# A change to a kernel

A Trainium2 kernel in Tile. Each change is traced through the code before it is run; then its result is given, and at the end why.

## The inputs

From the reference program:

~~~python
D_MODEL = 1024
BATCH = 1
SEQ = 2048
DEPTH = 1
RET_HEADS = 4
RET_DK = 64
RET_DV = 128
RET_CHUNK = 128
RET_ROPE_BASE = 10000.0
SWA_HEADS = 8
SWA_KV_HEADS = 2
SWA_HEAD_DIM = 64
SWA_GROUP = SWA_HEADS // SWA_KV_HEADS
WINDOW = 128
SWA_BLOCK = WINDOW
NUM_BUCKETS = 32
MAX_DISTANCE = 128
RET_QK = RET_HEADS * RET_DK
RET_V = RET_HEADS * RET_DV
SWA_Q = SWA_HEADS * SWA_HEAD_DIM
SWA_KV = SWA_KV_HEADS * SWA_HEAD_DIM
D_MIX = RET_V + SWA_Q
SPLIT_SIZES = (RET_QK, RET_QK, RET_V, RET_V, SWA_Q, SWA_KV, SWA_KV, SWA_Q)
D_IN = sum(SPLIT_SIZES)
NORM_EPS = 1e-6
GN_EPS = 1e-5
NEG_INF = -1e30
kernel_name = "hybrid_retention_swa_sink_layer"
_drawn_inputs = setup_inputs
def setup_inputs(seed: int = 0) -> dict:
    key = jax.random.key(seed)
    ks = jax.random.split(key, 9)
    f32 = jnp.float32
    x = jax.random.normal(ks[0], (BATCH, SEQ, D_MODEL), f32)
    norm_w = 1.0 + 0.02 * jax.random.normal(ks[1], (D_MODEL,), f32)
    w_in = jax.random.normal(ks[2], (D_MODEL, D_IN), f32) * D_MODEL ** -0.5
    ret_norm_w = 1.0 + 0.02 * jax.random.normal(ks[3], (RET_V,), f32)
    q_norm_w = 1.0 + 0.02 * jax.random.normal(ks[4], (SWA_HEAD_DIM,), f32)
    k_norm_w = 1.0 + 0.02 * jax.random.normal(ks[5], (SWA_HEAD_DIM,), f32)
    sinks = 0.5 * jax.random.normal(ks[6], (SWA_HEADS,), f32)
    rel_bias = 0.1 * jax.random.normal(ks[7], (NUM_BUCKETS, SWA_HEADS), f32)
    w_out = jax.random.normal(ks[8], (D_MIX, D_MODEL), f32) * D_MIX ** -0.5
    return {"x": x, "norm_w": norm_w, "w_in": w_in, "ret_norm_w": ret_norm_w,
            "q_norm_w": q_norm_w, "k_norm_w": k_norm_w, "sinks": sinks,
            "rel_bias": rel_bias, "w_out": w_out}
def setup_inputs(seed=0):
    import zlib
    import numpy as np
    out = dict(_drawn_inputs(seed))
    spreads = {}
    factors = {'norm_w': 3.249,
     'ret_norm_w': 7.665,
     'q_norm_w': 8.0,
     'k_norm_w': 8.0,
     'sinks': 8.0,
     'rel_bias': 8.0}
    for name, (base, spread) in spreads.items():
        noise = np.random.default_rng([zlib.crc32(name.encode()), seed]).standard_normal(out[name].shape)
        drawn = base * np.exp(spread * noise) if base else spread * noise
        out[name] = __import__('jax').numpy.asarray(drawn.astype(out[name].dtype))
    for name, factor in factors.items():
        out[name] = (out[name] * factor).astype(out[name].dtype)
    return out
~~~

## The kernel

This version passes the check below. Parts that the changes do not touch are left out, as marked.

~~~python
import bisect
import itertools
import numpy as np
import concourse.bass as bass
import concourse.tile as tile
from concourse import mybir
from concourse._compat import with_exitstack
from concourse.masks import make_identity
F32 = mybir.dt.float32
F32R = mybir.dt.float32r
I32 = mybir.dt.int32
U16 = mybir.dt.uint16
AF = mybir.ActivationFunctionType
ALU = mybir.AluOpType
PSUM = bass.MemoryType.PSUM
DRAM = bass.MemoryType.DRAM
S, D = 2048, 1024
P = 128
NCH = S // P
NP = NCH // 2
HALF = P // 2
KT = D // P
RH, RDK, RDV = 4, 64, 128
AH, KVH, HD = 8, 2, 64
GRP = AH // KVH
NEG = -1e30
NORM_EPS = 1e-6
GN_EPS = 1e-5
RSQRT_MAGIC = 1597463007.0
FIRST_PAIRS = 2
NORMED = 4
BASED = 4
SUMMED = 4
CAP = {"k": 90, "lg": 4, "pT": 2, "vn": 1, "bank": 8}
WIDE = {"k": 512, "lg": 640, "pT": 1280, "vn": 1152}
SMALL, COUNTS = 3, {"ms": 1, "rxt": 1, "rqk0t": 1, "rqk1t": 1, "state": 4, "sT": 2}
SHARE = {"x": 11, "raw": 92, "acc": 58, "wr": 28, "wh": 19, "att": 17, "ret": 35, "rin": 87, "gate": 25, "mix": 53, "norm": 14, "res": 7, "turned": 18, "vn": 3, "first": 5, "block": 3, "rest": 6}
AHEAD_OF = {"x": 5.0, "wh": 8.0}
AHEAD, SPARE, SPARED = 14.5, 5, ("raw", "wr")
STEPS = ((1, 2), (6,), (5,), (7, 4), (3,))
class Turns:
    def __init__(self, many):
        groups = [range(p, min(p + many, NP)) for p in range(0, NP, many)]
        self.all = [(m, p) for step in STEPS for group in groups for m in step for p in group]
        self.at = {mp: i for i, mp in enumerate(self.all)}
        self.first = {m: min(self.at[m, p] for p in range(NP)) for m in range(1, 8)}
FOURS, THREES, TWOS = Turns(4), Turns(3), Turns(2)
OPENING = 4
SEM = 0.06
WARM = 4
BACKLOG = 1.5
LATE = 0.7
CUTS = {"quarters": 1, "eighths": 2, "columns": 3, "bands": 4}
ENDS = {}
CHANGE, LESSER = 0.2, 0.13
PIECE, FIRST, ASKED, LONG, MORE = 256, 193, 320, 5.5, 1.0125
LATER, CROWD, MOST, SOONER = 2.0, 0.25, 2, 22.0
SETTLED, INSIDE = 0.8, 0.3
def change(a, b):
    return 0.0 if a == b else LESSER if 0 < a < 3 and 0 < b < 3 else CHANGE
class Buf:
    def __init__(self, tag=None, shape=None, dtype=F32, name="", share=None, ap=None):
        self.tag, self.shape, self.dtype, self.name, self.share = tag, shape, dtype, name, share
        self.ap, self.left, self.end, self.slot = ap, 0, 0.0, None
        self.writer, self.readers = None, []
    def __call__(self):
        return self.ap
class Part(Buf):
    def __init__(self, whole, of):
        super().__init__()
        self.whole, self.of = whole, of
    def __call__(self):
        return self.of(self.whole())
class Op:
    __slots__ = ("cost", "go", "bufs", "new", "due", "after", "left", "ready", "n", "end", "seen", "set", "label", "by", "many")
class Program:
    def __init__(self, alloc, engines):
        self.ops, self.alloc, self.engines = [], alloc, engines
    def op(self, cost, go, r=(), w=(), due=0.0, table=None, label="", also=(), many=0):
        o = Op()
        o.cost, o.go, o.due, o.after, o.set, o.label, o.many = cost, go, due + SHIFT.get(label, 0.0), [], table, label, many * MORE
        o.n, o.left, o.ready, o.end, o.seen, o.by = len(self.ops), 0, 0.0, 0.0, 0.0, None
        deps = set()
        for b in r:
            if b.writer is not None:
                deps.add(b.writer)
        for b in w:
            if b.writer is not None:
                deps.add(b.writer)
            deps.update(b.readers)
        for b in r:
            b.readers.append(o)
        for b in w:
            b.writer, b.readers = o, []
        o.bufs = list(dict.fromkeys((*r, *w, *also)))
        for b in o.bufs:
            b.left += 1
        o.new = [b for b in (*w, *also) if b.ap is None and b.tag]
        for d in deps:
            if d is not o:
                d.after.append(o)
                o.left += 1
        self.ops.append(o)
        return o
    def emit(self):
        engines = self.engines
        avail = {e: [] for e in engines}
        free = dict.fromkeys(engines, 0.0)
        port, table, bus, cut = 0.0, None, 0.0, 0
        cap = dict(CAP)
        slots = {t: [(0.0, i) for i in range(n)] for t, n in cap.items()}
        used = dict.fromkeys(SHARE, 0)
        count = len(self.ops)
        place, border, asked = 0.0, FIRST, {}
        def late(o, s, occ):
            b, wait = border, 0.0
            while b <= place + o.many:
                a = b - ASKED
                at = s + (a - place) / o.many * occ if a >= place else asked.get(b, -LONG)
                wait = max(wait, at + LONG - s - (b - place) / o.many * occ)
                b += PIECE
            return wait
        def offer(o):
            for e in o.cost:
                bisect.insort(avail[e], (o.due, o.n, o))
# ... lines 126 to 128 left out
        done, now = 0, 0.0
        while done < count:
# ... lines 131 to 195 left out
            for b in o.new:
                if b.ap is None:
                    b.slot = slots[b.tag].pop(0)[1]
                    if b.share:
                        used[b.share] += 1
                    b.ap = self.alloc(b)
            if e == "Q":
                occ, lat, more = o.cost[e]
                bus = max(bus, s) + occ
                free[e] = max(s + more, bus - BACKLOG)
                o.end = bus + lat
            else:
                if wait:
                    s = s - 2.0 + wait
                if e == "A" and o.set:
                    table = o.set
                free[e] = s + occ
                o.end = s + lat
                if shared:
                    port = s + occ
                if e == "T":
                    s = max(free_before, o.ready, room) if o.set else s
                    s += change(cut, CUTS.get(o.set, 0))
                    cut = ENDS.get(o.set, CUTS.get(o.set, 0))
                    s += late(o, s, occ)
                    while border <= place + o.many:
                        border += PIECE
                    a = border - ASKED
                    while a <= place + o.many:
                        asked[a + ASKED] = s + max(a - place, 0) / max(o.many, 1) * occ if a >= place else asked.get(a + ASKED, s)
                        a += PIECE
                    place += o.many
                    free[e] = s + occ
                    o.end = s + lat
            o.seen = free[e]
            if e == "T" and o.set is None:
                now = max(now, o.due)
            o.go(engines[e])
            done += 1
            if LOG is not None:
                LOG.append((e, s, free[e], o))
            for b in o.bufs:
                b.left -= 1
                b.end = max(b.end, o.end)
                if not b.left and b.tag:
                    bisect.insort(slots[b.tag], (b.end + SEM, b.slot))
                    if b.share:
                        used[b.share] -= 1
            for d in o.after:
                d.left -= 1
                same = len(d.cost) == 1 and e in d.cost and e in ("T", "A", "Q") and not o.label.startswith("load")
                t = o.seen if same and e != "Q" else o.end + SEM
                if e == "Q" and now > 0:
                    t += LATE
                if t > d.ready:
                    d.ready, d.by = t, o
                if not d.left:
                    offer(d)
        self.time = max(free.values())
    def stuck(self, avail, used, slots):
        lines = [f"no operation can go: {used} { {t: len(f) for t, f in slots.items()} }"]
        for e, found in avail.items():
            for due, _, o in found[:4]:
                lines.append(f"{e} {due:.1f} {o.label} needs {[(b.name, b.share) for b in o.new if b.ap is None]}")
        raise RuntimeError("\n".join(lines))
LOG = None
SHIFT = {"store ": -1, "square qk": -0.25, "step": -0.5, "normalise": 0.5, "lo x": -0.5, "add res": 0.5, "hi w": -0.25, "turn by dma": 0.5}
TURN = (1.9635, 2.7, 1.35)
HELD = {"sums": ((3, 1), (3, 7), (5, 2), (5, 3), (5, 4), (5, 5), (6, 4), (6, 6), (6, 7)), "ro": (2, 4, 8, 9, 10, 15), "q": (1, 3, 7, 9, 13), "gates": (5,), "so": (8, 9, 12, 14, 15)}
TURNED = {"q": range(NCH), "qk": range(NCH), "gated": (0, 1, 6, 8, 15)}
EARLIER_Q, EARLIER_K = 3.0, 3.5
SCALED = (-7.0, 3.9)
def dve(n, two=False, lat=0.08):
    return (0.067 + n / 960, 0.067 + n / 960 + lat, two)
def act(n, more=0.0):
    return (0.094 + n / 1200 + more, 0.2 + n / 1200 + more, False)
def pool(n, two=True):
    return (0.05 + n * (2.34e-3 if two else 1.08e-3), 0.13 + n * (2.34e-3 if two else 1.08e-3), True)
def both(n):
    return {"V": dve(n, True)}
def small(n=1):
    return {"V": (0.09 * n, 0.17 * n, True)}
def f32r(n, count):
    t = count * (n / 2400 + 0.0135)
    return {"T": (t, t + 0.2, False)}
def f32(n, count):
    t = count * (n / 600 + 0.01)
    return {"T": (t, t + 0.25, False)}
def turns(count):
    t = 0.104 * count - 0.062
    return {"T": (t, t + 0.25, False)}
def dma(kb, issue=0.45):
    return {"Q": (0.0315 + kb / 320.95, 2.6, issue)}
VALUES = {"T": (2.46, 2.66, False)}
class Order:
    def __init__(self, tc):
        self.tc, self.last = tc, None
    def put(self, ins):
        if self.last is not None:
            self.tc.add_manual_dep(
                ins.ins,
                self.last.ins.name,
                mybir.DependencyInfo(mybir.DependencyClass.NoSync, mybir.DependencyReason.DATA),
                reason="order of the program",
            )
        self.last = ins
        return ins
class Engine:
    def __init__(self, order, engine):
        self.order, self.engine = order, engine
    def __getattr__(self, name):
        op = getattr(self.engine, name)
        return lambda *a, **k: self.order.put(op(*a, **k))
@with_exitstack
def layer(ctx, tc, xt, xfirst, xtok, nw, w_in, w_rn, qkw, sinks, biasg, rope, decays, dmask, gpow, w_out, out):
    nc = tc.nc
    order = Order(tc)
    V, G, A, Q, T = (Engine(order, e) for e in (nc.vector, nc.gpsimd, nc.scalar, nc.sync, nc.tensor))
    const = ctx.enter_context(tc.tile_pool(name="const", bufs=1))
    sbuf = ctx.enter_context(tc.tile_pool(name="pool", bufs=1))
    little = ctx.enter_context(tc.tile_pool(name="small", bufs=1))
    psum = ctx.enter_context(tc.tile_pool(name="psum", bufs=1, space=PSUM))
    dram = ctx.enter_context(tc.tile_pool(name="dram", bufs=1, space=DRAM))
    def alloc(b):
        tag = f"{b.tag}{b.slot}"
        if b.tag == "bank":
            return psum.tile([P, 512], F32, tag=tag, name=b.name)
        if b.tag in WIDE:
            return sbuf.tile([P, WIDE[b.tag]], b.dtype, tag=tag, name=b.name)
        return little.tile(b.shape, F32, tag=tag, name=b.name)
    prog = Program(alloc, {"V": V, "G": G, "A": A, "Q": Q, "T": T})
    op = prog.op
    def kb(name, share, dtype=F32):
        return Buf("k", None, dtype, name, share)
    def hb(name):
        return sb(name, [P, 256])
    def wide(name, share=None):
        return Buf(name, None, F32, name, share)
    def sb(name, shape):
        return Buf(name, shape, F32, name)
    def ps(share="rest", name="m"):
        return Buf("bank", None, F32, name, share)
    def fixed(shape, name, dtype=F32):
        return Buf(name=name, ap=const.tile(shape, dtype, name=name))
    def scratch(shape, name, n, dtype=F32):
        t = dram.tile([n, *shape], dtype, name=name)
        return [Buf(name=name, ap=t[i]) for i in range(n)]
    def given(ap):
        return Buf(ap=ap)
    BESIDE = {"A": (0.4, 3.5, False)}
    def load(b, src, due, kbytes=256, to=lambda t: t, cost=None, also=(), of=lambda t: t):
        op(
            cost or dma(kbytes), lambda e: e.dma_start(to(b()), of(src())), [src], [b], due, label=f"load {b.name}",
            also=also,
        )
    def store(dst, b, due, kbytes=256, of=lambda t: t):
        op(dma(kbytes), lambda e: e.dma_start(dst(), of(b())), [b], [dst], due, label=f"store {b.name}")
    def turn_by_dma(t, to, planes, due, of=None, also=()):
        apart = kb("apart", "turned")
        op(
# ... lines 356 to 371 left out
    def f(t):
        return t.bitcast(F32)
    ident = fixed([P, P], "ident")
    nw_sb = fixed([P, KT], "nw_sb")
    wr = fixed([P, 4], "wr")
# ... lines 377 to 394 left out
    akv_rows = dram.tile([(NCH + 1) * P, 512], F32, name="aq1_dram")
# ... lines 396 to 402 left out
    def rsqrt(eng, y, x, n, due, yb, xb, tag, cost=None):
# ... lines 404 to 412 left out
        for _ in range(3):
# ... lines 414 to 426 left out
            for go, r, w in steps:
                op(c, go, r, w, due, label="rsqrt")
    def split(raw, n, due, share, name, scale=None):
        hi, lo = kb(name, share, F32R), kb(name, share, F32R)
        if scale is None:
# ... lines 432 to 455 left out
    def combine(a, b, alu, n, due, place=None, share=None, name="", scale=None):
# ... lines 457 to 472 left out
    def weights(src, c0, n, scale, base, seq):
        W = {m: [None] * 4 for m in range(1, 8)}
        at = {m: base + seq.first[m] for m in W}
        col, cols = scale
        def raw(q, i, due):
            t = kb("w", "wr")
            k, c = 4 * (q // 2) + i, c0 + q % 2 * n
            load(
                t, given(src[k * P : (k + 1) * P, c : c + n]), due - 3, n // 2, lambda t: t[:, :n],
            )
            return t
        def by(k):
            return (col, k) if k < cols else None
        def part(m, i, t, scale=None):
            W[m][i] = split(t, n, at[m] - 1.5 + 0.1 * i, "wh", "w", scale)
# ... lines 488 to 518 left out
        return W
    def blocks(src, base, seq, keep):
        B, held = {}, {}
        for m, p in seq.all:
            due = base + seq.at[m, p]
            if m in (1, 2):
                late = keep and m == 1 and p < OPENING
                held[m, p] = src(p, m - 1, base + seq.first[6] - 8 + 1.4 * p if late else due - 3)
                if late:
                    continue
            elif m == 6:
                soon = base + seq.first[6] - 4 + 1.4 * p
                a11, a21, a22 = held[1, p], src(p, 2, soon - 4), src(p, 3, soon - 4)
                s1 = held[5, p] = combine(a21, a22, ALU.add, 512, soon, None, "raw", "x")
                s2 = held[6, p] = combine(s1, a11, ALU.subtract, 512, soon, None, "raw", "x")
                held[7, p] = combine(a11, a21, ALU.subtract, 512, due + 2, a21)
                held[3, p] = combine(held[2, p], s2, ALU.subtract, 512, due + 2, held[2, p])
                held[4, p] = a22
                if keep:
                    for i, k in enumerate((5, 6, 7, 3)):
                        if (k, p) in HELD["sums"]:
                            sums[k, p] = held[k, p]
                        else:
                            store(keep[i][p], held[k, p], base + seq.at[k, p] + 1)
            B[m, p] = split(held[m, p], 512, due - 0.6, "x", "x")
        return B
    sums = {}
    def kept_blocks(base, seq):
        B = {}
        of = {
            1: lambda p: x_in(2 * p, 0), 2: lambda p: x_in(2 * p, 1), 4: lambda p: x_in(2 * p + 1, 1),
            5: lambda p: s_dram[0][p], 6: lambda p: s_dram[1][p], 7: lambda p: s_dram[2][p], 3: lambda p: s_dram[3][p],
        }
        for m, p in seq.all:
            due = base + seq.at[m, p]
            t = sums.get((m, p))
            if t is None:
                t = kb("x", "raw")
                load(t, of[m](p), due - 2.5)
            B[m, p] = split(t, 512, due - 0.6, "x", "x")
        return B
    def x_in(c, half):
        return given(xt[c, :, half * 512 : half * 512 + 512])
    def x_quarter(p, q, due):
        t = kb("x", "raw")
        load(t, x_in(2 * p + q // 2, q % 2), due)
        return t
    def opening():
        made = []
        for k in range(KT // 2):
            t, hi, lo = kb("x", "raw"), kb("x", "x", F32R), kb("x", "x", F32R)
            load(t, given(xfirst[k]), -4.95 + 0.1 * k)
            parts = []
            for i in range(2):
                c, due = slice(i * 256, (i + 1) * 256), -2.0 + 0.1 * k + 0.01 * i
                h, l = (Part(t, lambda t, c=c: t[:, c]) for t in (hi, lo))
                op(
                    {"A": act(256), "V": dve(256)} if k == 0 else {"A": act(256)},
                    lambda e, t=t, h=h, c=c: e.activation(h(), t()[:, c], AF.Copy) if e is A else e.tensor_copy(h(), t()[:, c]),
                    [t], [h], due, label="hi x", also=(hi, lo),
                )
                op(
                    both(256), lambda e, t=t, h=h, l=l, c=c: e.tensor_tensor(l(), t()[:, c], f(h()), ALU.subtract),
                    [t, h], [l], due, label="lo x", also=(hi, lo),
                )
                parts.append((h, l))
            made.append((hi, lo, parts))
        return made
    turn = Buf(name="turn", ap=())
    def products(B, W, n, base, seq, sink, plus=None, opening=None):
        s, u, t, bank = {}, {}, {}, {}
        def passes(m, acc, xh, xl, cols, k, d, goes_on, parts, which):
            wh, wl = W[m][k]
            def go(e):
                for i in which:
                    a, b = ((xh, wh), (xh, wl), (xl, wh))[i]
                    e.matmul(
                        acc()[:, :n], a()[:, cols], b()[:, :n], start=(not goes_on and k == i == 0),
                        stop=(k == 3 and i == 2), skip_group_check=goes_on,
                    )
            pairs = ((parts[0], wh), (parts[0], wl), (parts[1], wh))
            reads = list(dict.fromkeys(b for i in which for b in pairs[i]))
            op(f32r(n, len(which)), go, reads, [acc, turn], d, label=f"product {m}", also=(xh, xl, wh, wl),
               many=2 * len(which))
        for m, p in seq.all:
            d = base + seq.at[m, p]
            goes_on = m in (2, 4)
            if plus and (m, p) == seq.all[-1]:
                last_product(B[m, p], W[m], d, t[p], p)
                break
            if not goes_on:
                bank[p] = ps("first" if opening else "block", "acc")
            acc = bank[p]
            if m > 1 or p >= OPENING or not opening:
                xh, xl = B[m, p]
                for k in range(4):
                    passes(m, acc, xh, xl, slice(k * P, (k + 1) * P), k, d, goes_on, (xh, xl), (0, 1, 2))
            elif p == OPENING - 1:
                for k, (xh, xl, parts) in enumerate(opening):
                    for which in ((0,), (1,), (2,)) if k < 3 else ((0, 1, 2),):
                        for q in range(OPENING):
                            due = (OPENING * k + q) / 4
                            passes(m, bank[q], xh, xl, slice(q * P, (q + 1) * P), k, due, False, parts[q // 2], which)
            def copy(dst, acc=acc, due=d - 3):
                op(
                    {"A": act(n)}, lambda e: e.activation(dst()[:, :n], acc()[:, :n], AF.Copy),
                    [acc], [dst], due, label="copy " + dst.name,
                )
                return dst
            def add(dst, a, acc=acc, due=d - 3):
                op(
                    {"V": dve(n)}, lambda e: e.tensor_tensor(dst()[:, :n], acc()[:, :n], a()[:, :n], ALU.add),
                    [acc, a], [dst], due, label="add " + dst.name,
                )
                return dst
            def more(dst, a, due):
                op(both(n), lambda e: e.tensor_tensor(dst(), dst(), a(), ALU.add), [dst, a], [dst], due, label="more")
                return dst
            if m == 1:
                if not opening or p >= OPENING:
                    s[p] = copy(kb("s", "acc"))
                elif p == OPENING - 1:
                    for q in range(OPENING):
                        s[q] = copy(kb("s", "acc"), bank[q], 2.6 + q)
            elif m == 2:
                r = plus(p, 0, 0, d) if plus else None
                sink(p, 0, 0, add(r, r) if plus else copy(kb("c", "acc")), d)
            elif m == 6:
                u[p] = add(s[p], s[p])
            elif m == 5:
                t[p] = add(kb("t", "acc"), u[p])
                if plus:
                    more(u[p], plus(p, 1, 0, d + 10), d + 10)
            elif m == 7:
                r = add(kb("r", "acc"), t[p])
                if plus:
                    r = more(plus(p, 1, 1, d), r, d + 1)
                    more(t[p], plus(p, 0, 1, base + seq.at[3, p] - 3), base + seq.at[3, p] - 3)
                sink(p, 1, 1, r, d)
            elif m == 4:
                sink(p, 1, 0, add(u[p], u[p]), d)
            else:
                sink(p, 0, 1, add(t[p], t[p]), d)
    def last_product(x, w, d, t, p):
        xh, xl = x
        for c in (slice(0, 384), slice(384, 512)):
            acc, n = ps("block", "acc"), c.stop - c.start
            for k in range(4):
                wh, wl = w[k]
                def go(e, acc=acc, c=c, n=n, wh=wh, wl=wl, k=k):
                    for j, (a, b) in enumerate(((xh, wh), (xh, wl), (xl, wh))):
                        e.matmul(
                            acc()[:, :n], a()[:, k * P : (k + 1) * P], b()[:, c], start=(k == j == 0),
                            stop=(k == 3 and j == 2),
                        )
                op(f32r(n, 3), go, [xh, xl, wh, wl], [acc, turn], d, label="product 3", many=6)
            r = Part(t, lambda t, c=c: t[:, c])
            op(
                {"V": dve(n)}, lambda e, r=r, acc=acc, n=n: e.tensor_tensor(r(), acc()[:, :n], r(), ALU.add), [acc, t], [r],
                d - 3, label="add t", also=(t,),
            )
            store(given(out[2 * p + 1, :, 512 + c.start : 512 + c.stop]), r, d + 1, n // 2)
    def spill(to, n):
        def sink(p, row, col, b, due):
            store(to[col][2 * p + row], b, due + 4, n // 2, lambda t: t[:, :n])
        return sink
    def norms(base, step):
        for c in range(NCH):
            for j in range(2):
                t, q = kb("xk", "norm"), ssq[c // NP]
                load(t, given(xtok[c, :, j * 512 : (j + 1) * 512]), base + step * c - 1)
                op(
                    {"A": act(512, 0.1)},
                    lambda e, t=t, q=q, c=c, j=j: e.activation(
                        t(), t(), AF.Square, accum_out=q()[:, c % NP, j : j + 1]
                    ),
                    [t], [t, q], base + step * c, label="square x",
                )
        due = base + step * NCH
        ms = sb("ms", [P, NCH])
        for i in range(2):
            h = slice(i * NP, (i + 1) * NP)
            op(
                small(), lambda e, i=i, h=h: e.tensor_tensor(ms()[:, h], ssq[i]()[:, :, 0], ssq[i]()[:, :, 1], ALU.add),
# ... lines 703 to 715 left out
    def retention(at):
        for i, (t, r) in enumerate(zip(factors, (rstd_all, rsq_all))):
            def go(e, t=t, r=r, i=i):
                by, many = "p (c m) h -> p c m h", [P, NCH // BASED, BASED, RH]
                e.tensor_tensor(
                    t().rearrange(by, m=BASED), dec()[:, i].unsqueeze(1).to_broadcast(many),
                    r().rearrange("p (c m) -> p c m", m=BASED).unsqueeze(3).to_broadcast(many), ALU.mult,
                )
            op({"V": (0.25, 0.33, True)}, go, [dec, r], [t], at(0) - 6, label="factors")
        op(
            {"V": (0.25, 0.33, True)}, lambda e: e.tensor_tensor(squares(), factors[0](), factors[0](), ALU.mult),
            [factors[0]], [squares], at(0) - 6, label="factors",
        )
        chunks = []
        for c in range(NCH):
# ... lines 731 to 743 left out
            for i, t in enumerate((tcos, tsin)):
                def go(e, t=t, a=a, phases=phases, o=c % NP * 64 + i * 32):
                    h = "p (h f) -> p h f"
                    e.tensor_tensor(
                        t().rearrange(h, f=32), a().rearrange(h, f=32),
                        phases()[:, o : o + 32].unsqueeze(1).to_broadcast([P, 16, 32]), ALU.mult,
                    )
                op(both(512), go, [a0, a1, phases], [t], soon, label="rotary", also=(a,))
            for i, alu in enumerate((ALU.subtract, ALU.add)):
                def go(e, i=i, alu=alu, tcos=tcos, tsin=tsin, qk=qk):
                    r = "p (h a f) -> p h a f"
                    x, y = (tcos, tsin) if i == 0 else (tsin, tcos)
                    e.tensor_tensor(
                        qk().rearrange("p (a b f) -> p a b f", b=2, f=32)[:, :, i, :],
                        x().rearrange(r, h=2, f=32)[:, 0],
                        y().rearrange(r, h=2, f=32)[:, 1],
                        alu,
                    )
                op(both(256), go, [tcos, tsin], [qk], soon + 0.1, label="rotary sum")
            def go(e, qk=qk, c=c):
                for h in range(RH):
                    k = qk()[:, 256 + h * RDK : 256 + (h + 1) * RDK]
                    e.activation(k, k, AF.Copy, scale=factors[1]()[:, c, h : h + 1])
# ... lines 767 to 771 left out
                def go(e, pt=pt, qk=qk):
                    for i in range(4):
                        e.transpose(pt()[:, i * P : (i + 1) * P], qk()[:, i * P : (i + 1) * P], ident())
# ... lines 775 to 778 left out
        halves = (slice(0, 64), slice(64, 128))
        state, ready, inside = None, {}, None
        norm = {}
# ... lines 782 to 784 left out
                def go(e, ro=ro, pro=pros[i], i=i, moves=moves):
                    for to, of in moves:
                        e.activation(
                            ro()[to, :].rearrange("p (a b d) -> p a b d", a=2, b=2)[:, :, i, :],
                            pro()[of, 0:256].rearrange("p (a d) -> p a d", a=2), AF.Copy,
                        )
# ... lines 791 to 796 left out
            def go(e, st=st, ro=ro, c=c):
                for h in range(RH):
                    e.bn_stats(st()[:, c % NORMED, h, :], ro()[:, h * P : (h + 1) * P])
# ... lines 800 to 805 left out
            def go(e):
                for pr in range(2):
                    for i in range(2):
                        for b, p in enumerate(pkv):
                            h, r = 2 * pr + i, halves[b]
                            e.matmul(
                                p()[halves[i], pr * P : (pr + 1) * P], qk()[r, 256 + h * 64 : 256 + (h + 1) * 64],
                                v()[r, h * P : (h + 1) * P], start=True, stop=True,
                            )
# ... lines 815 to 818 left out
            def go(e):
                for pr in range(2):
                    for b, q in enumerate(halves):
                        for i, r in enumerate(halves):
                            o, k = 256 + pr * 64, pr * P + b * 64
                            e.matmul(
                                pros[i]()[q, o : o + 64], qkT()[r, 256 + k : 256 + k + 64], qkT()[r, k : k + 64],
                                start=True, stop=True,
                            )
                for pr in range(2):
                    for b in range(2):
                        for i, r in enumerate(halves):
                            o, k = pr * P, pr * P + b * 64
                            if states[b]:
                                e.matmul(
                                    pros[i]()[halves[i ^ b], o : o + P], qkT()[r, k : k + 64], states[b]()[r, o : o + P],
                                    start=(pr == 0), stop=False, skip_group_check=True,
                                )
            return go, [qkT] + [t for t in states[:2] if t], pros, sT, 2.5 if c == 0 else 3.2
        def outputs(c, pros, sTs):
            *_, v, v0, v1 = chunks[c]
            def go(e):
                for pr in range(2):
                    for i in range(2):
                        for b, r in enumerate(halves):
                            s, h = slice(pr * P, (pr + 1) * P), 2 * pr + i
                            e.matmul(
                                pros[i]()[halves[i ^ b], s], sTs[i]()[r, pr * 64 : pr * 64 + 64], v()[r, h * P : (h + 1) * P],
                                start=(c == b == pr == 0), stop=(pr == 1), skip_group_check=True,
                            )
            return go, [*sTs, v0, v1], pros, [v], 2
        for step in range(-1, NCH + 1):
# ... lines 851 to 866 left out
            if 0 <= step < NCH:
# ... lines 868 to 872 left out
                many += n
            def go(e, made=made):
                for m in made:
                    m(e)
# ... lines 877 to 908 left out
                    def go(e, state=state):
                        for pr in range(2):
                            s = state()[:, pr * P : (pr + 1) * P]
                            e.activation(s, s, AF.Copy, scale=gp()[:, pr : pr + 1])
# ... lines 913 to 917 left out
        of = lambda t: t()[:, c0 : c0 + NORMED].rearrange("p c h -> p (c h)")
        for go, r, w in (
            (lambda e: e.tensor_tensor(mdif(), sv(1), sv(4), ALU.subtract), [st], [mdif]),
            (lambda e: e.tensor_tensor(vsum(), sv(2), sv(5), ALU.add), [st], [vsum]),
            (lambda e: e.tensor_tensor(msum(), sv(1), sv(4), ALU.add), [st], [msum]),
            (lambda e: e.scalar_tensor_tensor(mdif(), mdif(), 0.25, mdif(), op0=ALU.mult, op1=ALU.mult), [mdif], [mdif]),
            (
# ... lines 925 to 941 left out
            def go(e, ro=ro, c=c):
                for h in range(RH):
                    hs, k = slice(h * P, (h + 1) * P), c % NORMED * RH + h
                    e.activation(ro()[:, hs], ro()[:, hs], AF.Identity, scale=rg()[:, k : k + 1], bias=nmu()[:, k : k + 1])
# ... lines 946 to 985 left out
        at = akv_rows[c * P : (c + 1) * P, 128:256]
# ... lines 987 to 992 left out
        def go(e):
            for b in range(9):
                for u, q in enumerate(QUARTERS):
                    for g, r in enumerate((L, H)):
                        t = pTs[g]()[q, :].rearrange("p (i b s) -> p i b s", b=5, s=32)
                        k = b // 5
                        if b == 4:
                            x = t[:, 0:4, 4, :]
                            part, x = pavs[u]()[r, 0 : 2 * P], bass.AP(x.tensor, x.offset, [x.ap[0], [512, 2], [160, GRP], [1, 32]])
                            part = part.rearrange("p (k i s) -> p k i s", k=2, s=32)
                        else:
                            part, x = pavs[u]()[r, k * P : (k + 1) * P].rearrange("p (i s) -> p i s", s=32), t[:, 4 * k : 4 * k + 4, b - 4 * k, :]
                        e.matmul(
                            part, n()[q, b * P + g * 64 : b * P + g * 64 + 64], x, start=(b == 0), stop=(b in (4, 8)),
                            skip_group_check=True,
                        )
# ... lines 1009 to 1011 left out
            def go(e, so=so, k=k):
                for u in range(4):
                    e.activation(
                        so().rearrange("p (i u s) -> p i u s", u=4, s=32)[:, :, u, :],
                        pavs[u]()[:, k * P : (k + 1) * P].rearrange("p (i s) -> p i s", s=32), AF.Copy,
                    )
# ... lines 1018 to 1023 left out
    def free_of(pair):
        return [free_of.of[pair]] if pair in free_of.of else []
    free_of.of = {}
# ... lines 1027 to 1030 left out
        at = 2 * (p - FIRST_PAIRS * (p >= FIRST_PAIRS)) + row
# ... lines 1032 to 1054 left out
        def by_token(t):
            return t()[:, c0 : c0 + n].unsqueeze(2).to_broadcast([P, n, 10])
# ... lines 1057 to 1064 left out
    L, H = slice(0, 64), slice(64, 128)
    QUARTERS = [slice(i * 32, i * 32 + 32) for i in range(4)]
    def turned(c, a, b, fac, facs, due, ks_t):
        qn, kn = kb("qn", "att"), sb("kn", [P, P])
        hd = "p (h d) -> p h d"
        def go(e):
            e.tensor_tensor(
                qn().rearrange(hd, d=HD), a().rearrange(hd, d=HD), fac()[:, 0:8].unsqueeze(2).to_broadcast([P, 8, HD]),
                ALU.mult,
            )
# ... lines 1075 to 1077 left out
        op(both(512), go, [a, facs], [qn], soon, label="qn")
# ... lines 1079 to 1095 left out
            def go(e):
                for i in range(4):
                    e.transpose(pq()[:, i * P : (i + 1) * P], qn()[:, i * P : (i + 1) * P], ident())
# ... lines 1099 to 1102 left out
            def go(e):
                e.activation(
                    here().rearrange("p (b t) -> p b t", t=P)[:, 1:3, :], pk()[:, 0:P].unsqueeze(1).to_broadcast([P, 2, P]),
                    AF.Copy, scale=wqk(),
                )
# ... lines 1108 to 1122 left out
        def go(e):
            for (k, i), (b, j) in where.items():
                for u, q in enumerate(QUARTERS):
                    for g, r in enumerate((L, H)):
                        o = i * P + u * 32
                        e.matmul(
                            pls[g, b]()[q, j * 160 : j * 160 + 160], qTs[k]()[r, o : o + 32],
                            ks_t()[r, k * 256 + u * 32 : k * 256 + u * 32 + 160], start=True, stop=True,
                        )
# ... lines 1132 to 1148 left out
                def go(e, pl=pl, outs=outs, nmps=nmps, bias=bias, items=items, g=g):
                    for (k, i), out, nmp, bt in zip(items, outs, nmps, bias):
                        o, h = where[k, i][1] * 160, 2 * i + g
                        e.tensor_tensor_reduce(
                            out(), pl()[:, o : o + 160], bt()[:, g * 160 : g * 160 + 160],
                            1.0, nsnk()[:, h : h + 1], ALU.add, ALU.min, nmp(),
                        )
# ... lines 1156 to 1160 left out
                def go(e, outs=outs, nmps=nmps, denps=denps):
                    for out, nmp, denp in zip(outs, nmps, denps):
                        e.activation(out(), out(), AF.Exp, scale=-1.0, bias=nmp(), accum_out=denp())
# ... lines 1164 to 1196 left out
        def go(e):
            e.tensor_tensor(es(), den(), es(), ALU.add)
            e.reciprocal(rden(), es())
        op(small(2), go, [es, *dens], [es, rden], due + 1.8, label="denominator", also=(den,))
    mixes = {}
    def gate(n, c, due, g):
        o = (held_ro, held_so)[n].get(c)
        if o is None:
# ... lines 1205 to 1217 left out
            def go(e):
                gv = g().rearrange("p (m g d) -> p m g d", g=KVH, d=HD)
                rden = rden_all[c // SUMMED]()[:, c % SUMMED, :].rearrange("p (m g) -> p m g", g=KVH).unsqueeze(3)
                e.tensor_tensor(gv, gv, rden.to_broadcast([P, GRP, KVH, HD]), ALU.mult)
# ... lines 1222 to 1224 left out
            def go(e):
                for i in range(4):
                    e.transpose(pm()[:, i * P : (i + 1) * P], o()[:, i * P : (i + 1) * P], ident())
# ... lines 1228 to 1235 left out
    def gates(p, row, col, b, due):
        c = 2 * p + row
        if row == col == 0:
            done, due, g = due, GATE[0] + p * GATE[1], b
            if p not in HELD["gates"]:
                store(g_dram[p], b, done)
                g = kb("g", "gate")
                load(g, g_dram[p], due - 4)
            gate(0, c, due, g)
        else:
            need = 3 * n7 + (THREES.at[1 + col, p] if row else THREES.first[6] - 4 + 1.4 * p)
            gate(col, c, max(due + 0.5, GATE[0] + 0.5, need - LEAD), b)
    def residual(p, row, col, due):
        res = kb("res", "res")
        load(res, given(xtok[2 * p + 1 - row, :, col * 512 : (col + 1) * 512]), due - 4)
        return res
    def result(p, row, col, b, due):
        store(given(out[2 * p + 1 - row, :, col * 512 : (col + 1) * 512]), b, due + 1)
# ... lines 1254 to 1258 left out
    def go(e):
        for _ in range(WARM):
            e.matmul(pw()[:, 0:256], zero.broadcast_to([P, P]), zero.broadcast_to([P, 256]), start=True, stop=True)
# ... lines 1262 to 1266 left out
        label="no values",
    )
    n7 = 7 * NP
    def small_loads(due):
        for t, src in ((gp, gpow), (dec, decays), (tri, dmask), (wr, w_rn), (snk, sinks), (wq, qkw)):
            load(t, given(src), due, 16)
# ... lines 1273 to 1276 left out
    products(B2, W2, 512, 0, FOURS, qk_sums, opening=opening())
# ... lines 1278 to 1292 left out
WIN = (57.0, 4.75)
RET = (121.5, 1.95)
GATE = (136.0, 6.45)
LEAD = 5.0
_SHAPES = {
# ... lines 1298 to 1301 left out
def _columns():
    rq, rk, rv, rg, sq, sk, sv, sg = np.split(
        np.arange(2816), np.cumsum([256, 256, 512, 512, 512, 128, 128])
    )
    half = lambda a, h: a.reshape(RH, 2, 32)[:, h, :].ravel()
    pairs = lambda a: a.reshape(KVH, GRP, HD).transpose(1, 0, 2).ravel()
    return np.concatenate(
        [half(rq, 0), half(rk, 0), half(rq, 1), half(rk, 1), rv[:256], pairs(sq), sk, sv, rv[256:], rg, pairs(sg)]
    )
def _rows():
    swa = 512 + np.arange(512).reshape(KVH, GRP, HD).transpose(1, 0, 2).ravel()
    return np.concatenate([np.arange(512), swa])
def _constants():
# ... lines 1315 to 1323 left out
    tri = np.tile((k[None, :] >= k[:, None]).astype(np.float32), (2, 1))
# ... lines 1325 to 1327 left out
def _bias_index():
    dist = np.arange(P)[:, None] + P - np.arange(2 * P)[None, :]
    n = np.maximum(dist, 0)
    large = 16 + (np.log(np.maximum(n, 1) / 16.0) / np.log(8.0) * 16).astype(np.int64)
    bucket = np.where((dist >= 0) & (dist < P), np.where(n < 16, n, np.minimum(large, 31)), -1)
    first = np.where(np.arange(2 * P)[None, :] < P, -1, bucket)
    return np.stack([np.concatenate([b[u : u + 32, u : u + 160] for u in range(0, P, 32)]) for b in (first, bucket)])
def kernel(x, norm_w, w_in, ret_norm_w, q_norm_w, k_norm_w, sinks, rel_bias, w_out):
# ... lines 1336 to 1345 left out
    given = {
# ... lines 1347 to 1352 left out
        "qkw": np.tile(np.stack([q_norm_w, k_norm_w], axis=1), (KVH, 1)),
# ... lines 1354 to 1363 left out
    for name, shape in _SHAPES.items():
# ... lines 1365 to 1367 left out
        args.append(nc.dram_tensor(f"in_{name}", shape, F32, kind="ExternalInput").ap())
    out = nc.dram_tensor("out_0", (NCH, P, D), F32, kind="ExternalOutput").ap()
# ... lines 1370 to 1374 left out
~~~

## The check

Each version is built for the chip and then run in the instruction-level simulator with its race detector on. The run must end, and the outputs must be finite and agree with the reference within bounds. A version can fail by a data race, a semaphore race, a deadlock, NaN or inf, wrong values, a read of memory that it has not written, or a refusal by the build. The simulator fills memory that was never written with NaN and refuses most reads of bytes that still belong to an earlier tile. Tile gives a tile its slot at its first write; tiles of one tag take their slots in the order in which the code first writes them, while other ready work may be reordered; a deadlock over slots is found when the kernel is built. The race detector takes semaphore waits and drains, with what follows from them, as order. Queue order serves between TensorE's matmuls and transposes, except in the row-tile case below; on another engine it does not order a compute instruction's write after an earlier compute instruction's read, whatever the distance. It also counts as data races, when nothing orders them, two engines on one PSUM bank and 32-partition quadrant, reads included; two matmuls from different row tiles of one tiling mode into one bank and quadrant; and two Pool instructions in which different Q7 cores both read or both write the same 16 partitions, the cores being counted from each operand's start partition. A wait on an engine's compute instruction covers its earlier compute instructions. Most reads of SBUF or PSUM bytes last written under another tensor's name are refused, padding included.

## Change 1, to the kernel above

~~~diff
--- before.py
+++ after.py
@@ -34,17 +34,20 @@
 CAP = {"k": 90, "lg": 4, "pT": 2, "vn": 1, "bank": 8}
 WIDE = {"k": 512, "lg": 640, "pT": 1280, "vn": 1152}
 SMALL, COUNTS = 3, {"ms": 1, "rxt": 1, "rqk0t": 1, "rqk1t": 1, "state": 4, "sT": 2}
-SHARE = {"x": 11, "raw": 92, "acc": 58, "wr": 28, "wh": 19, "att": 17, "ret": 35, "rin": 87, "gate": 25, "mix": 53, "norm": 14, "res": 7, "turned": 18, "vn": 3, "first": 5, "block": 3, "rest": 6}
+SHARE = {"x": 11, "raw": 92, "acc": 58, "wr": 28, "wh": 20, "att": 17, "ret": 35, "rin": 87, "gate": 25, "mix": 53, "norm": 14, "res": 7, "turned": 18, "vn": 3, "first": 5, "block": 3, "rest": 6}
 AHEAD_OF = {"x": 5.0, "wh": 8.0}
 AHEAD, SPARE, SPARED = 14.5, 5, ("raw", "wr")
 STEPS = ((1, 2), (6,), (5,), (7, 4), (3,))
 class Turns:
-    def __init__(self, many):
+    def __init__(self, many, apart=False):
         groups = [range(p, min(p + many, NP)) for p in range(0, NP, many)]
         self.all = [(m, p) for step in STEPS for group in groups for m in step for p in group]
+        if apart:
+            self.all.remove((3, 0))
+            self.all.insert(self.all.index((4, groups[-1][0])), (3, 0))
         self.at = {mp: i for i, mp in enumerate(self.all)}
         self.first = {m: min(self.at[m, p] for p in range(NP)) for m in range(1, 8)}
-FOURS, THREES, TWOS = Turns(4), Turns(3), Turns(2)
+FOURS, THREES, TWOS = Turns(4), Turns(3, True), Turns(2)
 OPENING = 4
 SEM = 0.06
 WARM = 4
@@ -260,6 +263,9 @@
         raise RuntimeError("\n".join(lines))
 LOG = None
 SHIFT = {"store ": -1, "square qk": -0.25, "step": -0.5, "normalise": 0.5, "lo x": -0.5, "add res": 0.5, "hi w": -0.25, "turn by dma": 0.5}
+TILED = {0: (8, 56)}
+TILE_GAP = 0.0055
+LAG = 15
 TURN = (1.9635, 2.7, 1.35)
 HELD = {"sums": ((3, 1), (3, 7), (5, 2), (5, 3), (5, 4), (5, 5), (6, 4), (6, 6), (6, 7)), "ro": (2, 4, 8, 9, 10, 15), "q": (1, 3, 7, 9, 13), "gates": (5,), "so": (8, 9, 12, 14, 15)}
 TURNED = {"q": range(NCH), "qk": range(NCH), "gated": (0, 1, 6, 8, 15)}
@@ -277,6 +283,9 @@
     return {"V": (0.09 * n, 0.17 * n, True)}
 def f32r(n, count):
     t = count * (n / 2400 + 0.0135)
+    return {"T": (t, t + 0.2, False)}
+def tiled(n, count):
+    t = count * (n / 2400 + TILE_GAP)
     return {"T": (t, t + 0.2, False)}
 def f32(n, count):
     t = count * (n / 600 + 0.01)
@@ -585,40 +594,63 @@
             made.append((hi, lo, parts))
         return made
     turn = Buf(name="turn", ap=())
+    relay = Buf(name="relay", ap=())
+    def behind(ins, other):
+        tc.add_manual_dep(
+            ins.ins, other.ins.name, mybir.DependencyInfo(mybir.DependencyClass.Sync, mybir.DependencyReason.DATA),
+            reason="one half of the rows after the other",
+        )
     def products(B, W, n, base, seq, sink, plus=None, opening=None):
         s, u, t, bank = {}, {}, {}, {}
-        def passes(m, acc, xh, xl, cols, k, d, goes_on, parts, which):
+        def piece(e, m, acc, x, cols, k, i, rows=None, goes_on=False, start=False, stop=False):
+            a, b = ((x[0], W[m][k][0]), (x[0], W[m][k][1]), (x[1], W[m][k][0]))[i]
+            r = slice(0, P) if rows is None else slice(rows * HALF, rows * HALF + HALF)
+            return e.matmul(acc()[:, :n], a()[r, cols], b()[r, :n], start=start, stop=stop, skip_group_check=goes_on or rows is not None)
+        def passes(m, acc, x, cols, k, d, goes_on, parts, which):
             wh, wl = W[m][k]
             def go(e):
                 for i in which:
-                    a, b = ((xh, wh), (xh, wl), (xl, wh))[i]
-                    e.matmul(
-                        acc()[:, :n], a()[:, cols], b()[:, :n], start=(not goes_on and k == i == 0),
-                        stop=(k == 3 and i == 2), skip_group_check=goes_on,
-                    )
+                    piece(e, m, acc, x, cols, k, i, None, goes_on, not goes_on and k == i == 0, k == 3 and i == 2)
             pairs = ((parts[0], wh), (parts[0], wl), (parts[1], wh))
             reads = list(dict.fromkeys(b for i in which for b in pairs[i]))
-            op(f32r(n, len(which)), go, reads, [acc, turn], d, label=f"product {m}", also=(xh, xl, wh, wl),
+            op(f32r(n, len(which)), go, reads, [acc, turn], d, label=f"product {m}", also=(*x, wh, wl),
                many=2 * len(which))
-        for m, p in seq.all:
+        def halves(slots, d):
+            if not any(slots):
+                return
+            made, reads, writes = [], [], []
+            for both_halves in slots:
+                for rows, j, q in both_halves:
+                    m, p = chain[j]
+                    x, w, (k, i) = B[m, p], W[m][q // 3], divmod(q, 3)
+                    made.append((j, q, (m, bank_of[j], x, slice(k * P, (k + 1) * P), k, i, rows, True,
+                                        rows == 1 and q == 0 and m not in (2, 4), rows == 0 and q == 11)))
+                    reads += (x[i == 2], w[i == 1])
+                    writes.append(bank_of[j])
+            def go(e):
+                for j, q, a in made:
+                    ins = piece(e, *a)
+                    if a[6] == 1 and q == 11:
+                        last[j] = ins
+                    elif a[6] == 0 and q == 0:
+                        behind(ins, last[j])
+            op(tiled(n, len(slots)), go, list(dict.fromkeys(reads)), [*dict.fromkeys(writes), turn], d,
+               label="product", many=2 * len(made))
+        def handed(j, d):
+            def go(e):
+                ins = e.nop(nofuse=True)
+                behind(ins, last[j])
+                last[j] = ins
+            op({"G": (0.05, 0.2, False)}, go, [bank_of[j]], [relay], d, label="handed")
+        def done(k):
+            if k > 0 and k % 12 == 11:
+                finish(*chain[k // 12], bank_of[k // 12])
+        def begin(m, p):
+            if m not in (2, 4):
+                bank[p] = ps("first" if opening else "block", "acc")
+            return bank[p]
+        def finish(m, p, acc):
             d = base + seq.at[m, p]
-            goes_on = m in (2, 4)
-            if plus and (m, p) == seq.all[-1]:
-                last_product(B[m, p], W[m], d, t[p], p)
-                break
-            if not goes_on:
-                bank[p] = ps("first" if opening else "block", "acc")
-            acc = bank[p]
-            if m > 1 or p >= OPENING or not opening:
-                xh, xl = B[m, p]
-                for k in range(4):
-                    passes(m, acc, xh, xl, slice(k * P, (k + 1) * P), k, d, goes_on, (xh, xl), (0, 1, 2))
-            elif p == OPENING - 1:
-                for k, (xh, xl, parts) in enumerate(opening):
-                    for which in ((0,), (1,), (2,)) if k < 3 else ((0, 1, 2),):
-                        for q in range(OPENING):
-                            due = (OPENING * k + q) / 4
-                            passes(m, bank[q], xh, xl, slice(q * P, (q + 1) * P), k, due, False, parts[q // 2], which)
             def copy(dst, acc=acc, due=d - 3):
                 op(
                     {"A": act(n)}, lambda e: e.activation(dst()[:, :n], acc()[:, :n], AF.Copy),
@@ -659,6 +691,38 @@
                 sink(p, 1, 0, add(u[p], u[p]), d)
             else:
                 sink(p, 0, 1, add(t[p], t[p]), d)
+        first, end = TILED.get(base // NP // 7, (len(seq.all), 0))
+        chain, bank_of, last = seq.all[first:end], [], {}
+        for m, p in seq.all:
+            d = base + seq.at[m, p]
+            if plus and (m, p) == seq.all[-1]:
+                last_product(B[m, p], W[m], d, t[p], p)
+                break
+            if first <= seq.at[m, p] < end:
+                j = seq.at[m, p] - first
+                bank_of.append(begin(m, p))
+                for q in (0, 3, 6, 9):
+                    of, k = range(q, q + 3), 12 * j + q - LAG
+                    halves([[(1, j, i)] + ([(0, *divmod(12 * j + i - LAG, 12))] if k >= 0 else []) for i in of], d)
+                    done(k + 2)
+                handed(j, d)
+                if j == len(chain) - 1:
+                    for k in range(12 * j + 12 - LAG, 12 * j + 12, 3):
+                        halves([[(0, *divmod(i, 12))] for i in range(k, k + 3)], d + 0.5)
+                        done(k + 2)
+                continue
+            acc, x, goes_on = begin(m, p), None, m in (2, 4)
+            if m > 1 or p >= OPENING or not opening:
+                x = B[m, p]
+                for k in range(4):
+                    passes(m, acc, x, slice(k * P, (k + 1) * P), k, d, goes_on, x, (0, 1, 2))
+            elif p == OPENING - 1:
+                for k, (xh, xl, parts) in enumerate(opening):
+                    for which in ((0,), (1,), (2,)) if k < 3 else ((0, 1, 2),):
+                        for q in range(OPENING):
+                            due = (OPENING * k + q) / 4
+                            passes(m, bank[q], (xh, xl), slice(q * P, (q + 1) * P), k, due, False, parts[q // 2], which)
+            finish(m, p, acc)
     def last_product(x, w, d, t, p):
         xh, xl = x
         for c in (slice(0, 384), slice(384, 512)):
~~~

### Trace

1. Hunks in order.
- `SHARE["wh"]` goes from 19 to 20 of the "k" slots (CAP stays 90).
- `Turns` gets `apart`. THREES moves (3,0) in front of (4,6).
- `TILED`, `TILE_GAP`, `LAG = 15` and the cost function `tiled` are added.
- `relay` and `behind` (a Sync dependency) are added.
- `products` gets `piece`, `halves`, `handed` (a Pool nop), `done`, `begin` and `finish`. Matmuls over rows 0-63 and 64-127 go into PSUM banks of share "first".
- The main loop gets the tiled branch. The rest is the old body, moved.

2. Which call is tiled? `TILED.get(base // NP // 7, ...)` with NP=8 gives key 0 for base 0 and keys 1 to 3 for 56, 112 and 168. The printed call `products(B2, W2, 512, 0, FOURS, ..., opening=opening())` has key 0. Otherwise first=56 and end=0, so no item is tiled. FOURS.all holds (1,0..3), (2,0..3), (1,4..7), (2,4..7), (6,0..7), (5,0..7), then the 7/4 groups, then (3,0..7). The chain is items 8 to 55, which is 48 items from (1,4) to (3,7). Opening pairs 0-3 stay outside it.

3. Are all pieces issued exactly once?
- j=0: rows=1, q 0..11; k = q-15 is negative, so no lower half.
- j=1, q=0: k=-3, none, and `done(-1)` is stopped by `k > 0`. At q=3, k=0, so lower pieces 0..2 of item 0 go.
- j=20: k runs 225, 228, 231, 234, so item 18 pieces 9..11 go first, then item 19 pieces 0..8.
- j=47: k runs 549..558, covering pieces up to 560. The tail covers 561..575 in five operations.

Each half therefore has pieces 0..575. `done` fires at 11, 23, ..., 563, 575, which is 48 finishes. The count closes.

4. Do both row tiles write one bank together? Upper pieces of item j use slots 12j..12j+11, and lower ones 12j+15..12j+26. In one slot the items are j and j-1 or j-2. The same `bank[p]` returns only for m 2 and 4, four items later. Live banks are distinct slots, so concurrent tiles hit different banks.

5. What orders the lower half after the upper half in one bank? PE queue order is not enough across row tiles. `last[j]` is the upper q=11 matmul. `handed` makes a Pool nop with a Sync dependency on it, and the lower q=0 matmul gets `behind(ins, last[j])`, where `last[j]` is now the nop. The Trainium skill's PSUM page warns that a trailing nop does not signal completion of earlier work. Here the nop itself waits on the matmul's semaphore before it signals, so that hazard does not arise. Lower q 1..11 follow q=0 behind that wait.

6. Does emission keep this Python state right? `handed` reads `bank_of[j]`, whose writer is the operation holding upper pieces 9..11, so it comes after it. The next write of that bank is in trip j+1 at q=3 (for j=47, the tail at k=564), and `deps.update(b.readers)` puts it after `handed`. `last[j]` is set and replaced in time. `put` may also lay a NoSync edge on the same pair as the Sync one. How the builder merges the two is not printed, so no fault rests on it.

7. The opposite case is an upper piece of m=2 onto a bank that m=1's lower half wrote. (2,4) is j=4 and starts at slot 48. (1,4) ends at slot 26, and `finish` places its ACT copy at trip 2. That copy waits for the lower matmuls, and (2,4) as a later writer waits for the copy. (7,p) to (4,p) goes the same way through the VectorE add. A recycled bank also waits for its reader.

8. Accumulation bits. Start is `rows == 1 and q == 0 and m not in (2, 4)`, so one clear happens per new bank, on its first matmul. The lower half never starts and all its columns are already set, so it adds. The PSUM page's rule (first matmul clears, the rest add) is met on all 128 output partitions. The sum over rows 64-127 and then 0-63 is the same product set of 12 pairs, only in another order.

9. Legality. Operands are `a()[r, cols]` and `b()[r, :n]`, both starting at partition 0 or 64. Output is 128x512 fp32, one bank. Row tiling at those starts agrees with the TensorE page. A nop on Pool touches no PSUM, and `bank_of[j]` is only a scheduling name there.

10. Capacity. Banks: at (6,0), j=8, live are (2,6) and (2,7) plus the new one. In a 1/2 or 7/4 group four are live, and "first" allows 5. x: items j, j-1 and j-2 hold 6 tiles of 11. wh: the 7/4 pair holds 16 tiles of 20. Lag delays a release by about two items, while the next set is needed at least four items later.

11. THREES: the order becomes ..., (7,6), (7,7), (3,0), (4,6), (4,7), (3,1..7). "block" 3 holds banks 6, 7 and the one for (3,0), exactly enough once (4,5) is read. W7 and W4 take 16 of wh, and 4 remain for the first two k of W3. W7's tiles free as (7,7) ends, so (3,0) proceeds. `t[0]` is made at (5,0), and its `more` is created at (7,0), before (3,0). (3,7) is still last, so `last_product` is unchanged. `first[3]` moves earlier; the weights ordering lines are left out.

12. Does moving the body into `finish` alter reads? `copy` and `add` bind the passed `acc`, which for the chain is `bank_of[k // 12]`, not the moving `bank[p]`. For m=6, `s[p]` was made by a finished m=1. For m=5, `u[p]` is eight items back against a lag of two. `s[q]` for the opening is still made at p=3. Reads in `halves` name exactly the hi or lo tile used by each i.

13. Forecast: no fault follows from the printed lines. The riskiest new access is the lower half's first matmul into a bank that the upper row tile has just written. `behind(ins, last[j])` through the Pool nop closes it. The remaining doubt is the builder's handling of doubled manual edges and the unseen slot scheduling.

Verdict before the run: it passes the check (chance of passing: 80 in 100).

### Result

The version passed the check. It also gave the right result on a Trainium2 chip.

## Why change 1 passed

A near version failed with a data race:

~~~text
PsumBankConflict: PSUM bank conflict (core 0): PE WRITE(acc_419) and the earlier PE WRITE(acc_419) both use PSUM bank 5, partitions 0-31, and nothing orders them: the earlier instruction is PE instruction #112 and engine PE is only synchronized with PE instructions through #64. PSUM collision: two Tensor Engine matmuls from different row tiles (stationary operands at SBUF partitions 64 and 0, tiling mode 64x128) write the same PSUM bank quadrant (partitions 0-127 and 0-127) without ordering. The PE array runs different row tiles of one tiling mode concurrently; on trn2 this is NRT error 1004 (PSUM_COLLISION) at 4 or more fp32 columns per matmul and silently wrong sums at 1-2 columns.
[cut]
~~~

From that version to this one (the hunks that bear on the fault; 2 others are left out):

~~~diff
--- before.py
+++ after.py
@@ -594,4 +595,10 @@
         return made
     turn = Buf(name="turn", ap=())
+    relay = Buf(name="relay", ap=())
+    def behind(ins, other):
+        tc.add_manual_dep(
+            ins.ins, other.ins.name, mybir.DependencyInfo(mybir.DependencyClass.Sync, mybir.DependencyReason.DATA),
+            reason="one half of the rows after the other",
+        )
     def products(B, W, n, base, seq, sink, plus=None, opening=None):
         s, u, t, bank = {}, {}, {}, {}
@@ -627,12 +634,16 @@
                         last[j] = ins
                     elif a[6] == 0 and q == 0:
-                        tc.add_manual_dep(
-                            ins.ins,
-                            last[j].ins.name,
-                            mybir.DependencyInfo(mybir.DependencyClass.Sync, mybir.DependencyReason.DATA),
-                            reason="one half of the rows after the other",
-                        )
+                        behind(ins, last[j])
             op(tiled(n, len(slots)), go, list(dict.fromkeys(reads)), [*dict.fromkeys(writes), turn], d,
                label="product", many=2 * len(made))
+        def handed(j, d):
+            def go(e):
+                ins = e.nop(nofuse=True)
+                behind(ins, last[j])
+                last[j] = ins
+            op({"G": (0.05, 0.2, False)}, go, [bank_of[j]], [relay], d, label="handed")
+        def done(k):
+            if k > 0 and k % 12 == 11:
+                finish(*chain[k // 12], bank_of[k // 12])
         def begin(m, p):
             if m not in (2, 4):
@@ -691,16 +702,13 @@
                 j = seq.at[m, p] - first
                 bank_of.append(begin(m, p))
-                halves([([(1, j, 0)] + ([(0, j - 2, 11)] if j > 1 else []))], d)
-                if j > 1:
-                    finish(*chain[j - 2], bank_of[j - 2])
-                for of in ((1, 2), (3, 4, 5), (6, 7, 8), (9, 10, 11)):
-                    halves([[(1, j, q)] + ([(0, j - 1, q - 1)] if j else []) for q in of], d)
+                for q in (0, 3, 6, 9):
+                    of, k = range(q, q + 3), 12 * j + q - LAG
+                    halves([[(1, j, i)] + ([(0, *divmod(12 * j + i - LAG, 12))] if k >= 0 else []) for i in of], d)
+                    done(k + 2)
+                handed(j, d)
                 if j == len(chain) - 1:
-                    halves([[(0, j - 1, 11)] if j else []], d + 0.5)
-                    if j:
-                        finish(*chain[j - 1], bank_of[j - 1])
-                    for of in ((0, 1, 2), (3, 4, 5), (6, 7, 8), (9, 10, 11)):
-                        halves([[(0, j, q)] for q in of], d + 0.5)
-                    finish(*chain[j], bank_of[j])
+                    for k in range(12 * j + 12 - LAG, 12 * j + 12, 3):
+                        halves([[(0, *divmod(i, 12))] for i in range(k, k + 3)], d + 0.5)
+                        done(k + 2)
                 continue
             acc, x, goes_on = begin(m, p), None, m in (2, 4)
~~~

Each bank now receives matmuls from two row tiles: rows 64-127, then rows 0-63. For one bank, the upper half ends at slot 12j+11 and the lower half starts at slot 12j+15. TensorE queue order does not separate these writes. The message states this rule, and the Trainium skill's PSUM page says that software must synchronise different row tiles on one bank.

The near version put its Sync dependency straight from the lower q=0 matmul to the upper q=11 one. Its message shows that the edge gave no sufficient wait: the earlier write is PE instruction #112, while PE was synchronised with PE instructions only through #64. Likely Tile drops a wait between two matmuls of TensorE. That pass is not printed.

Here `handed` issues `e.nop(nofuse=True)` on Pool, calls `behind(ins, last[j])`, and stores the nop in `last[j]`. The lower q=0 matmul then calls `behind` on the nop. Both edges cross engines, so both become real waits. Matmuls complete in order, so waiting for upper q=11 covers q 0 to 10, and lower q 1 to 11 issue behind q=0.

In the other direction, an upper m=2 or m=4 write waits for the ScalarE copy or VectorE add that read the earlier lower half. The version passed in the simulator and gave the right result on a chip.

The trace in hindsight. The forecast was right. Step 5 decided it: it found the row-tile hazard and the Pool nop that closes it. It did not ask whether a direct Sync edge between two matmuls would have been enough. The near run answers that: it was not. Steps 3, 7 and 10 recount correctly: 576 pieces per half, 48 finishes, five tail operations, (1,4) ending at slot 26 against (2,4) starting at slot 48, and at most four live "first" banks. Step 6 left open how doubled edges merge, and step 11 rested partly on left-out weight lines. The build, the simulator pass and the right result on the chip settle both doubts for this version.

To carry over. When a contraction is split into row tiles of one tiling mode that write one PSUM bank and quadrant, check that the second tile's first matmul comes behind a real wait that covers the first tile's last one, or behind an explicit drain. A manual Sync edge directly between two TensorE instructions did not give it here, while a relay through another engine's instruction did.
